# A change to a kernel

A Trainium2 kernel in Tile for eight cores. Each change is traced through the code before it is run; then its result is given, and at the end why.

## The inputs

From the reference program:

~~~python
D_MODEL = 2048
BATCH = 1
SEQ = 256
DEPTH = 1
CHUNK = 64
EPS = 1e-6
M_HEADS = 8
M_QK_DIM = 128
M_V_DIM = D_MODEL // M_HEADS
M_CONV = 4
M_QK = M_HEADS * M_QK_DIM
M_V = M_HEADS * M_V_DIM
A_HEADS = 32
A_KV_HEADS = 4
A_HEAD_DIM = D_MODEL // A_HEADS
A_Q = A_HEADS * A_HEAD_DIM
A_KV = A_KV_HEADS * A_HEAD_DIM
WINDOW = 128
WINDOW_CHUNKS = WINDOW // CHUNK
P_HEADS = 8
P_KEYS = 128
P_EXPERTS = P_KEYS * P_KEYS
P_TOPK = 16
P_QDIM = 256
P_HALF = P_QDIM // 2
P_TOKEN_BLOCK = 128
IN_SPLITS = (M_QK, M_QK, M_V, M_V, M_HEADS, M_HEADS, A_Q, A_KV, A_KV, D_MODEL, D_MODEL)
N_IN = M_QK * 2 + M_V * 2 + M_HEADS * 2 + A_Q + A_KV * 2 + D_MODEL * 2
kernel_name = "hybrid_mlstm_swa_sink_peer_block"
_drawn_inputs = setup_float32
def setup_float32(seed: int = 0) -> dict:
    key = jax.random.key(0)
    ks = jax.random.split(key, 20)
    f32 = jnp.float32
    L = DEPTH
    def nrm(k, shape, scale):
        return jax.random.normal(k, shape, f32) * scale
    return {
        'x': jax.random.normal(ks[0], (BATCH, SEQ, D_MODEL), f32),
        'norm1_w': 1.0 + nrm(ks[1], (L, D_MODEL), 0.02),
        'w_in': nrm(ks[2], (L, D_MODEL, N_IN), D_MODEL ** -0.5),
        'conv_w': nrm(ks[3], (L, M_CONV, 2 * M_QK), M_CONV ** -0.5),
        'b_igate': nrm(ks[4], (L, M_HEADS), 0.1),
        'b_fgate': 3.0 + 3.0 * jax.random.uniform(ks[5], (L, M_HEADS), f32),
        'mlstm_norm_w': 1.0 + nrm(ks[6], (L, M_V_DIM), 0.02),
        'q_norm_w': 1.0 + nrm(ks[7], (L, A_HEAD_DIM), 0.02),
        'k_norm_w': 1.0 + nrm(ks[8], (L, A_HEAD_DIM), 0.02),
        'sinks': nrm(ks[9], (L, A_HEADS), 0.5),
        'w_proj_m': nrm(ks[10], (L, M_V, D_MODEL), M_V ** -0.5),
        'w_proj_a': nrm(ks[11], (L, A_Q, D_MODEL), A_Q ** -0.5),
        'w_out': nrm(ks[12], (L, D_MODEL, D_MODEL), D_MODEL ** -0.5),
        'norm2_w': 1.0 + nrm(ks[13], (L, D_MODEL), 0.02),
        'w_peer_q': nrm(ks[14], (L, D_MODEL, P_HEADS * P_QDIM), D_MODEL ** -0.5),
        'sub_keys': nrm(ks[15], (L, 2, P_KEYS, P_HALF), P_HALF ** -0.5),
        'expert_u': nrm(ks[16], (L, P_EXPERTS, D_MODEL), D_MODEL ** -0.5),
        'expert_v': nrm(ks[17], (L, P_EXPERTS, D_MODEL), P_HEADS ** -0.5),
    }
def setup_float32(seed=0):
    import zlib
    import numpy as np
    out = dict(_drawn_inputs(seed))
    spreads = {}
    factors = {'b_igate': 64.0,
     'mlstm_norm_w': 10.242,
     'q_norm_w': 8.0,
     'k_norm_w': 7.537,
     'sinks': 8.0,
     'norm2_w': 8.895}
    for name, (base, spread) in spreads.items():
        noise = np.random.default_rng([zlib.crc32(name.encode()), seed]).standard_normal(out[name].shape)
        drawn = base * np.exp(spread * noise) if base else spread * noise
        out[name] = __import__('jax').numpy.asarray(drawn.astype(out[name].dtype))
    for name, factor in factors.items():
        out[name] = (out[name] * factor).astype(out[name].dtype)
    return out
def setup_inputs():
    return {k: jnp.asarray(v).astype(jnp.bfloat16) for k, v in setup_float32(0).items()}
~~~

## The kernel

This version passes the check below.

~~~python
from contextlib import ExitStack
from concourse import mybir
import concourse.bass as bass
ACT = mybir.ActivationFunctionType
ALU = mybir.AluOpType
AX = mybir.AxisListType
BF = mybir.dt.bfloat16
HF = mybir.dt.float16
F32 = mybir.dt.float32
U16 = mybir.dt.uint16
GROUPS = [list(range(8))]
EPS = 1e-6
KB = 1024
XS = 1.0 / 64
NL = 56
def input_shard_spec():
    ax = ("core_a", "core_b", "hbm")
    return {
        "expert_u": (None, ax, None),
        "expert_v": (None, ax, None),
        "w_proj_m": (None, None, ax),
        "w_proj_a": (None, None, ax),
        "w_peer_q": (None, None, ax),
        "sinks": (None, ax),
        "b_igate": (None, ax),
        "b_fgate": (None, ax),
    }
def kernel(tc, ins, outs):
    nc = tc.nc
    V, A, PE, PL, SP = nc.vector, nc.scalar, nc.tensor, nc.gpsimd, nc.sync
    out = outs[0]
    es = ExitStack()
    big = es.enter_context(tc.sbuf_pool(name="big", bufs=1))
    cst = es.enter_context(tc.sbuf_pool(name="cst", bufs=1))
    ptr = es.enter_context(tc.psum_pool(name="ptr", bufs=2))
    pmm = es.enter_context(tc.psum_pool(name="pmm", bufs=6))
    def at(shape, dt, kb, name):
        return big.tile(shape, dt, name=name, offset=int(kb * KB))
    cur = {"scr": 16 * KB}
    def scr(shape, dt, name, zone="scr"):
        n = 1
        for d in shape[1:]:
            n *= d
        n *= 4 if dt == F32 else 2
        n = (n + 31) // 32 * 32
        o = cur[zone]
        cur[zone] = o + n
        return big.tile(shape, dt, name=name, offset=o)
    def mm(name="mm", shape=(128, 512), dt=F32):
        return pmm.tile(list(shape), dt, name=name, tag="mm")
    def trt(shape, name="tr", dt=HF):
        return ptr.tile(list(shape), dt, name=name, tag="tr")
    ET = mybir.EngineType
    SYNC = mybir.DependencyInfo(mybir.DependencyClass.Sync, mybir.DependencyReason.DATA)
    def after(inst, dep):
        tc.add_manual_dep(getattr(inst, "ins", inst), getattr(dep, "ins", dep).name, SYNC, reason="load order")
        return inst
    pid = nc.partition_id()
    es.enter_context(tc.manual_schedule(engines={ET.PE, ET.Activation, ET.DVE, ET.SP, ET.Pool}))
    uT = [at([128, 8, 4, 32, 2], BF, 4 * j, f"uT{j}") for j in range(16)]
    us = {}
    wqk = at([128, 16, 256], BF, 64, "wqk")
    wvm = at([128, 16, 256], BF, 72, "wvm")
    wom = at([128, 16, 256], BF, 80, "wom")
    wqa = at([128, 16, 256], BF, 88, "wqa")
    wkv = at([128, 16, 144], BF, 96, "wkv")
    wg = [at([128, 16, 256], BF, 100.5, "wgm"), at([128, 16, 256], BF, 108.5, "wga")]
    xt = at([128, 2, 2048], BF, 128, "xt")
    xnT = at([128, 16, 256], HF, 136, "xnT")
    hall = [at([128, 8, 512], HF, 144, "hmall"), at([128, 8, 512], HF, 152, "haall")]
    wpj = [at([128, 16, 256], BF, 160, "wpm"), at([128, 16, 256], BF, 168.5, "wpa")]
    xown = cst.tile([128, 2, 256], BF, name="xown")
    ident = cst.tile([128, 128], BF, name="ident")
    idh = cst.tile([128, 128], HF, name="idh")
    identf = cst.tile([128, 128], F32, name="identf")
    onesf = cst.tile([128, 128], F32, name="onesf")
    tri = scr([128, 128], F32, "tri")
    io2 = cst.tile([128, 128, 2], HF, name="io2")
    io16 = cst.tile([128, 16], HF, name="io16")
    epst = cst.tile([128, 1], F32, name="epst")
    epsx = cst.tile([128, 1], F32, name="epsx")
    onesb = cst.tile([128, 128], BF, name="onesb")
    onesh = cst.tile([128, 128], HF, name="onesh")
    stg = scr([16, 128], BF, "stg")
    stgb = scr([16, 128], BF, "stgb")
    smol = cst.tile([128, 6], BF, name="smol")
    skn = scr([128, 2, 128], BF, "skn")
    zer = scr([128, 128], BF, "zer")
    V.memset(ident[:], 0.0)
    V.memset(zer[:], 0.0)
    V.memset(stgb[:], 0.0)
    V.memset(epst[:], EPS)
    V.memset(epsx[:], EPS * XS ** 2)
    V.memset(onesf[:], 1.0)
    V.memset(onesb[:], 1.0)
    V.memset(onesh[:], 1.0)
    xin = ins["x"][0].rearrange("(b p) d -> p b d", p=128)
    win = ins["w_in"][0].rearrange("(k p) c -> p k c", p=128)
    kp = lambda ap: ap.rearrange("(k p) c -> p k c", p=128)
    uin = ins["expert_u"][0].rearrange("(j p) d -> p j d", p=128)
    vin = ins["expert_v"][0].rearrange("(j p) d -> p j d", p=128)
    def uload(j, aa=range(4)):
        if j not in us:
            us[j] = at([128, 8, 512], BF, (117, 184.5, 176.5, 117, 184.5, 176.5, 117, 184.5)[j], f"us{j}")
        src = ins["expert_u"][0][256 * j:256 * j + 256, :].rearrange("(g y) (a d) -> a y g d", y=32, a=4)
        return [SP.dma_start(out=us[j][32 * a:32 * a + 32, :, :], in_=src[a]) for a in aa]
    def ut(j, hh=(0, 1)):
        for h in hh:
            V.transpose(out=uT[2 * j + h][:].rearrange("p b g y m -> p g b (y m)").bitcast(F32),
                        in_=us[j][:, 4 * h:4 * h + 4, :].bitcast(F32).rearrange("p g (b x) -> p g b x", x=32))
    SP.dma_start(out=xt[:, 0, :], in_=xin[:, 0, :])
    SP.dma_start(out=xt[:, 1, :], in_=xin[:, 1, :])
    A.preload_act_table_set("natural_log_exp_and_others")
    A.dma_start(out=stg[:], in_=ins["norm1_w"][0].rearrange("(k p) -> k p", p=128))
    A.dma_start(out=stgb[4:12, :], in_=ins["conv_w"][0].rearrange("j (a c) -> j a c", a=2)[:, :, bass.ds(pid * 128, 128)])
    A.dma_start(out=stgb[12:13, 0:64], in_=ins["q_norm_w"][0:1, :])
    A.dma_start(out=stgb[13:14, 0:64], in_=ins["k_norm_w"][0:1, :])
    PL.affine_select(out=ident[:], in_=ident[:], pattern=[[-1, 128]], compare_op=ALU.not_equal, fill=1.0, base=0, channel_multiplier=1)
    PL.dma_start(out=smol[:, 0:1], in_=ins["b_igate"][0].partition_broadcast(128))
    PL.dma_start(out=smol[:, 1:2], in_=ins["b_fgate"][0].partition_broadcast(128))
    PL.dma_start(out=smol[:, 2:6], in_=ins["sinks"][0].partition_broadcast(128))
    n2row = scr([1, 256], BF, "n2row")
    PL.dma_start(out=n2row[:].rearrange("o (a c) -> o a c", a=4), in_=ins["norm2_w"].rearrange("o (a r c) -> o a r c", a=4, r=8)[:, :, bass.ds(pid, 1), :].rearrange("o a r c -> o a (r c)"))
    PL.dma_start(out=stgb[2:4, :], in_=ins["mlstm_norm_w"][0].rearrange("(k p) -> k p", p=128))
    for h in range(2):
        SP.dma_start(out=wqa[:, 8 * h:8 * h + 8, :], in_=win[:, 8 * h:8 * h + 8, bass.ds(pid * 256 + 6160, 256)])
    SP.dma_start(out=wvm[:], in_=win[:, :, bass.ds(pid * 256 + 2048, 256)])
    kvh = pid // 2
    SP.dma_start(out=wkv[:, :, 0:16], in_=win[:, :, 6144:6160])
    SP.dma_start(out=wkv[:, :, 16:80], in_=win[:, :, bass.ds(kvh * 64 + 8208, 64)])
    SP.dma_start(out=wkv[:, :, 80:144], in_=win[:, :, bass.ds(kvh * 64 + 8464, 64)])
    SP.dma_start(out=wqk[:, :, 0:128], in_=win[:, :, bass.ds(pid * 128, 128)])
    SP.dma_start(out=wqk[:, :, 128:256], in_=win[:, :, bass.ds(pid * 128 + 1024, 128)])
    SP.dma_start(out=wom[:], in_=win[:, :, bass.ds(pid * 256 + 4096, 256)])
    SP.dma_start(out=wg[1][:], in_=win[:, :, bass.ds(pid * 256 + 10768, 256)])
    SP.dma_start(out=wg[0][:], in_=win[:, :, bass.ds(pid * 256 + 8720, 256)])
    SP.dma_start(out=skn[:], in_=ins["sub_keys"][0].rearrange("c k h -> k c h"))
    SP.dma_start(out=wpj[1][:], in_=kp(ins["w_proj_a"][0]))
    PL.affine_select(out=tri[:], in_=onesf[:], pattern=[[1, 128]], compare_op=ALU.is_ge, fill=0.0, base=0, channel_multiplier=-1)
    PL.iota(io2[:], pattern=[[1, 128], [0, 2]], base=0, channel_multiplier=0, allow_small_or_imprecise_dtypes=True)
    PL.iota(io16[:], pattern=[[1, 16]], base=0, channel_multiplier=0, allow_small_or_imprecise_dtypes=True)
    dmy = cst.tile([128, 8], F32, name="dmy")
    ss = cst.tile([128, 2, 2], F32, name="ss")
    sst = cst.tile([128, 2], F32, name="sst")
    lg = cst.tile([128, 2], F32, name="lg")
    rs1 = cst.tile([128, 2], F32, name="rs1")
    jnk = [[at([128, 1024], BF, 178.5 + 2 * b, f"jnk{b}") for b in range(2)], [at([128, 1024], BF, 182.5 + 2 * b, f"jnl{b}") for b in range(2)]]
    KG = ((0, 4, 1), (4, 7, 0), (7, 11, 1), (11, 13, 0), (13, 16, 1))
    NW = (30, 2, 3)
    vec = cst.tile([128, 32], F32, name="vec")
    wu = mm("wu")
    def warm(g):
        i0 = sum(NW[:g])
        for i in range(i0, i0 + NW[g]):
            PE.matmul(wu[:, 0:128], lhsT=ident[:], rhs=(ident if i == 0 else zer)[:], start=(i == 0), stop=(i == sum(NW) - 1))
    def xtrans(b):
        for (k0, k1, dv), t in zip(KG, xts):
            for k in range(k0, k1):
                PE.transpose(t[:, k - k0, b * 128:b * 128 + 128], xt[:, b, k * 128:k * 128 + 128], ident[:])
    def xevac(b):
        for (k0, k1, dv), t in zip(KG, xts):
            if dv:
                V.tensor_tensor(out=xnT[:, k0:k1, b * 128:b * 128 + 128], in0=t[:, 0:k1 - k0, b * 128:b * 128 + 128], in1=vec[:, k0:k1].unsqueeze(2).to_broadcast([128, k1 - k0, 128]), op=ALU.mult)
            else:
                for k in range(k0, k1):
                    A.mul(xnT[:, k, b * 128:b * 128 + 128], t[:, k - k0, b * 128:b * 128 + 128], vec[:, k:k + 1])
    warm(0)
    vt = trt([128, 16], "vt", BF)
    PE.transpose(vt[:], stg[:], ident[0:16, 0:16])
    V.tensor_scalar(out=vec[:, 0:16], in0=vt[:], scalar1=XS, scalar2=None, op0=ALU.mult)
    xts = [mm("xtr", (128, 4, 256), BF) for g in KG]
    xtrans(0)
    xevac(0)
    warm(1)
    xtrans(1)
    xevac(1)
    warm(2)
    V.tensor_copy(idh[:], ident[:])
    for b in range(2):
        A.activation(jnk[0][b][:], xt[:, b, 0:1024], ACT.Square, accum_out=ss[:, b, 0:1])
        V.scalar_tensor_tensor(out=jnk[1][b][:], in0=xt[:, b, 1024:2048], scalar=1.0, in1=xt[:, b, 1024:2048], op0=ALU.mult, op1=ALU.mult, accum_out=ss[:, b, 1:2])
    V.tensor_tensor(out=sst[:], in0=ss[:, :, 0], in1=ss[:, :, 1], op=ALU.add)
    A.activation(lg[:], sst[:], ACT.Ln, scale=XS ** 2 / 2048, bias=epsx[:])
    A.activation(rs1[:], lg[:], ACT.Exp, scale=-0.5)
    V.tensor_copy(identf[:], wu[:, 0:128])
    io1 = cst.tile([128, 16, 2], HF, name="io1")
    V.tensor_copy(io1[:], io2[:, bass.ds(pid * 16, 16), :])
    dgx = scr([128, 2, 128], HF, "dgx")
    for b in range(2):
        V.tensor_scalar(out=dgx[:, b, :], in0=idh[:], scalar1=rs1[:, b:b + 1], scalar2=None, op0=ALU.mult)
    epsb = cst.tile([128, 2], F32, name="epsb")
    hrs = cst.tile([128, 2], F32, name="hrs")
    V.tensor_scalar(out=epsb[:], in0=sst[:], scalar1=EPS * XS ** 2 / 2048, scalar2=EPS * EPS * XS ** 2, op0=ALU.mult, op1=ALU.add)
    V.tensor_scalar(out=hrs[:], in0=rs1[:], scalar1=0.5, scalar2=None, op0=ALU.mult)
    rbf = scr([128, 256], F32, "rbf")
    def nat(o, w, lo=0, n=128):
        for k in range(16):
            PE.matmul(o, lhsT=xnT[:, k, lo:lo + n], rhs=w[:, k, :], start=(k == 0), stop=(k == 15))
    def trn(o, w, c0):
        for k in range(16):
            PE.matmul(o, lhsT=w[:, k, c0:c0 + 128], rhs=xnT[:, k, :], start=(k == 0), stop=(k == 15))
    class Exchange:
        def __init__(self, *dsts):
            self.dsts = dsts
            self.cm = tc.collective(replica_groups=GROUPS, shared_outs=list(dsts), sems=len(dsts))
            self.cc = self.cm.__enter__()
            self.n = 0
            self.w = 0
            self.inc = []
        def trig(self, src, pat="R p f -> S p R f", a2a=False):
            i = self.n
            self.n += 1
            kw = {"rearrange": pat} if a2a else {"repeat": pat}
            self.inc.append(self.cc.remote_dma_broadcast_einops(self.dsts[i], src, remote_sem=self.cc.sems[i], **kw))
            return PL.memset(dmy[:], 0.0)
        def wait(self):
            i = self.w
            self.w += 1
            self.cc.wait_inc(self.cc.sems[i], self.inc[i], acquire=[self.dsts[i]])
            if self.w == len(self.dsts):
                self.cm.__exit__(None, None, None)
        def send(self, *a, **k):
            m = self.trig(*a, **k)
            self.wait()
            return m
    yall = [at([128, 8, 256], HF, 128 + 4 * m, f"yall{m}") for m in range(2)]
    xall = [at([128, 8, 256], BF, 56 + 4 * m, f"xall{m}") for m in range(2)]
    ssr = [cst.tile([128, 8, 1], F32, name=f"ssr{b}") for b in range(2)]
    iall = [cst.tile([128, 8, 48], HF, name=f"iall{b}") for b in range(2)]
    ex = Exchange(hall[1][:], hall[0][:], yall[0][:], yall[1][:], xall[0][:], ssr[0][:], xall[1][:], ssr[1][:], iall[0][:], iall[1][:])
    sg = [None, None]
    ggs = [None, None]
    def gate(z, m, mid=None):
        if m == 0:
            ggs[z] = mm("gg")
        gg = ggs[z]
        for k in range(16):
            if k == 6 and mid:
                mid()
            PE.matmul(gg[:, m * 256:m * 256 + 256], lhsT=wg[z][:, k, m * 128:m * 128 + 128], rhs=xnT[:, k, :], start=(k == 0), stop=(k == 15))
        if m == 1:
            s = at([128, 512], F32, 176.5 + 2 * z, f"sg{z}")
            sg[z] = s
    def gatef(z):
        s = sg[z]
        V.tensor_tensor(out=s[:].rearrange("p (m t) -> p m t", m=2), in0=ggs[z][:].rearrange("p (m t) -> p m t", m=2), in1=rbf[:].unsqueeze(1).to_broadcast([128, 2, 256]), op=ALU.mult)
        A.activation(s[:], s[:], ACT.Tanh, scale=0.5)
        V.tensor_scalar(out=s[:], in0=s[:], scalar1=1.0, scalar2=0.5, op0=ALU.add, op1=ALU.mult)
    for b in range(2):
        V.tensor_copy(xown[:, b, :].rearrange("p (a c) -> p a c", a=4), xt[:, b, :].rearrange("p (a r c) -> p a r c", a=4, r=8)[:, :, bass.ds(pid, 1), :].rearrange("p a r c -> p a (r c)"))
    qp = mm("qp")
    for h in range(2):
        for b in range(2):
            for k in range(8 * h, 8 * h + 8):
                PE.matmul(qp[:, b * 256:b * 256 + 256], lhsT=xnT[:, k, b * 128:b * 128 + 128], rhs=wqa[:, k, :], start=(k == 0 and b == 0), stop=(k == 15 and b == 1))
    sq = scr([128, 512], F32, "sq")
    A.activation(sq[:], qp[:], ACT.Square)
    n10 = cst.tile([128, 10], F32, name="n10")
    V.tensor_reduce(out=n10[:, 0:8], in_=sq[:].rearrange("p (a d) -> p a d", d=64), axis=AX.X, op=ALU.add)
    V.scalar_tensor_tensor(out=n10[:, 0:8].rearrange("p (b h) -> p b h", b=2), in0=n10[:, 0:8].rearrange("p (b h) -> p b h", b=2), scalar=1.0 / 64,
                           in1=epsb[:].unsqueeze(2).to_broadcast([128, 2, 4]), op0=ALU.mult, op1=ALU.add)
    A.activation(n10[:, 0:8], n10[:, 0:8], ACT.Ln)
    A.activation(n10[:, 0:8], n10[:, 0:8], ACT.Exp, scale=-0.5)
    qn = scr([128, 8, 64], HF, "qn")
    V.tensor_tensor(out=qn[:], in0=qp[:].rearrange("p (a d) -> p a d", d=64), in1=n10[:, 0:8].unsqueeze(2).to_broadcast([128, 8, 64]), op=ALU.mult)
    vau = scr([128, 2, 257], HF, "vau")
    V.memset(vau[:, :, 256:257], 1.0)
    vp = mm("vp")
    for b in range(2):
        nat(vp[:, b * 256:b * 256 + 256], wvm, b * 128)
    rp1 = trt([128, 256], "rp1", F32)
    PE.matmul(rp1[:], lhsT=onesh[:], rhs=dgx[:].rearrange("p b t -> p (b t)"), start=True, stop=True)
    V.tensor_copy(rbf[:], rp1[:])
    vt2 = trt([128, 20], "vt2", BF)
    PE.transpose(vt2[:, 0:16], stgb[:], ident[0:16, 0:16])
    for m in range(2):
        PE.transpose(vt2[:, 16 + 2 * m:17 + 2 * m], n2row[:].rearrange("o (q m) -> o m q", m=2)[:, m, :], ident[0:1, 0:1])
    V.tensor_copy(vec[:, 18:32], vt2[:, 2:16])
    V.tensor_copy(vec[:, 16:18], vt2[:, 16:20].rearrange("p (m o) -> p m o", o=2)[:, :, 0])
    kqs = cst.tile([64, 1], F32, name="kqs")
    V.scalar_tensor_tensor(out=kqs[:], in0=vec[0:64, 28:29], scalar=0.125, in1=vec[0:64, 29:30], op0=ALU.mult, op1=ALU.mult)
    mln = cst.tile([128, 2], F32, name="mln")
    V.tensor_scalar(out=mln[:], in0=vec[:, 18:20], scalar1=0.5, scalar2=None, op0=ALU.mult)
    cdg = at([128, 8, 128], BF, 176.5, "cdg")
    for j in range(8):
        V.tensor_scalar(out=cdg[:, j, :], in0=ident[:], scalar1=vec[:, 20 + 2 * (j % 4) + j // 4:21 + 2 * (j % 4) + j // 4], scalar2=None, op0=ALU.mult)
    nsk = cst.tile([128, 4], F32, name="nsk")
    V.tensor_scalar(out=nsk[:], in0=smol[:, 2:6], scalar1=-1.0, scalar2=None, op0=ALU.mult)
    kv = mm("kv")
    qt = trt([64, 4, 256], "qt")
    for c0, c1 in ((0, 80), (80, 144)):
        for b in range(2):
            nat(kv[:, b * 144 + c0:b * 144 + c1], wkv[:, :, c0:c1], b * 128)
        if c0 == 0:
            for h in range(4):
                for b in range(2):
                    PE.transpose(qt[:, h, b * 128:b * 128 + 128], qn[:, b * 4 + h, :], idh[:])
    qTa = scr([64, 4, 256], HF, "qTa")
    V.tensor_copy(qTa[:], qt[:])
    for b in range(2):
        A.mul(vau[:, b, 0:256], vp[:, b * 256:b * 256 + 256], rs1[:, b:b + 1])
    kvb = kv[:, 0:288].rearrange("p (b c) -> p b c", b=2)
    j4 = scr([128, 64], BF, "j4")
    for b in range(2):
        A.activation(j4[:], kv[:, b * 144 + 16:b * 144 + 80], ACT.Square, accum_out=n10[:, 8 + b:9 + b])
    gt = cst.tile([128, 2, 2], F32, name="gt")
    gr = cst.tile([128, 2, 2], F32, name="gr")
    for j in (1, 0):
        V.tensor_tensor(out=gr[:, j, :], in0=kvb[:, :, bass.ds(pid + 8 * j, 1)].rearrange("p b c -> p (b c)"), in1=rs1[:], op=ALU.mult)
    for j in (1, 0):
        V.tensor_scalar(out=gt[:, j, :], in0=gr[:, j, :], scalar1=smol[:, j:j + 1], scalar2=None, op0=ALU.add)
    fab = cst.tile([128, 2], F32, name="fab")
    V.scalar_tensor_tensor(out=fab[:], in0=gt[:, 1, :], scalar=-1.0, in1=gt[:, 1, :], op0=ALU.mult, op1=ALU.max)
    V.scalar_tensor_tensor(out=n10[:, 8:10], in0=n10[:, 8:10], scalar=1.0 / 64, in1=epsb[:], op0=ALU.mult, op1=ALU.add)
    A.activation(fab[:], fab[:], ACT.Exp, scale=-1.0)
    A.activation(fab[:], fab[:], ACT.Ln, bias=1.0)
    A.activation(n10[:, 8:10], n10[:, 8:10], ACT.Ln)
    A.activation(n10[:, 8:10], n10[:, 8:10], ACT.Exp, scale=-0.5)
    lf = cst.tile([128, 2], F32, name="lf")
    V.scalar_tensor_tensor(out=lf[:], in0=gt[:, 1, :], scalar=0.0, in1=fab[:], op0=ALU.min, op1=ALU.subtract)
    kn = scr([128, 2, 64], HF, "kn")
    for b in range(2):
        V.tensor_scalar(out=kn[:, b, :], in0=kv[:, b * 144 + 16:b * 144 + 80], scalar1=n10[:, 8 + b:9 + b], scalar2=None, op0=ALU.mult)
    vd = scr([128, 3, 2, 64], HF, "vd")
    for j, b, d0, d1, s0 in ((0, 0, 0, 128, 0), (1, 0, 0, 64, 64), (1, 1, 64, 128, 0), (2, 1, 0, 128, 0)):
        s1 = s0 + d1 - d0
        A.mul(vd[d0:d1, j, :, :], kv[s0:s1, b * 144 + 80:b * 144 + 144].unsqueeze(1).to_broadcast([d1 - d0, 2, 64]), rs1[s0:s1, b:b + 1])
    A.preload_act_table_set("exp_and_others")
    far = mm("far")
    qk = mm("qk")
    trn(qk[:, 0:256], wqk, 0)
    PE.matmul(far[:, 0:1], lhsT=tri[:], rhs=lf[:, 0:1], start=True, stop=True)
    PE.matmul(far[:, 1:2], lhsT=onesf[:], rhs=lf[:, 0:1], start=True, stop=False)
    PE.matmul(far[:, 1:2], lhsT=tri[:], rhs=lf[:, 1:2], start=False, stop=True)
    kt = trt([64, 256], "kt")
    for b in range(2):
        PE.transpose(kt[:, b * 128:b * 128 + 128], kn[:, b, :], idh[:])
    Fs = cst.tile([128, 2], F32, name="Fs")
    V.tensor_copy(Fs[:], far[:, 0:2])
    av = cst.tile([128, 2], F32, name="av")
    V.tensor_tensor(out=av[:], in0=gt[:, 0, :], in1=Fs[:], op=ALU.subtract)
    kTa = scr([64, 256], HF, "kTa")
    V.tensor_scalar(out=kTa[:], in0=kt[:], scalar1=kqs[:], scalar2=None, op0=ALU.mult)
    trn(qk[:, 256:512], wqk, 128)
    for b in range(2):
        PE.transpose(far[0:1, 2 + b * 128:130 + b * 128], av[:, b:b + 1], identf[:])
    cin = scr([128, 2, 259], HF, "cin")
    V.memset(cin[:, :, 0:3], 0.0)
    V.tensor_tensor(out=cin[:, :, 3:259], in0=qk[:].rearrange("p (a t) -> p a t", a=2), in1=rbf[:].unsqueeze(1).to_broadcast([128, 2, 256]), op=ALU.mult)
    Mb = mm("Mb")
    pes = []
    Ls = [mm("Lp") for b in range(2)]
    for b in range(2):
        L = Ls[b][:].rearrange("p (h s) -> p h s", h=4)
        for h in range(4):
            if b == 0:
                PE.matmul(L[:, h, :], lhsT=qTa[:, h, 0:128], rhs=kTa[:, 0:128], start=True, stop=True)
            else:
                PE.matmul(L[0:64, h, :], lhsT=qTa[:, h, 128:192], rhs=kTa[:, 64:192], start=True, stop=True)
                PE.matmul(L[64:128, h, :], lhsT=qTa[:, h, 192:256], rhs=kTa[:, 128:256], start=True, stop=True)
    cv = mm("cv")
    for a in range(2):
        for j in range(4):
            PE.matmul(cv[:, a * 256:a * 256 + 256], lhsT=cdg[:, 4 * a + j, :], rhs=cin[:, a, j:j + 256], start=(j == 0), stop=(j == 3))
    op_ = mm("op")
    nat(op_[:, 0:256], wom, 0)
    for b in range(2):
        L = Ls[b][:].rearrange("p (h s) -> p h s", h=4)
        if b == 0:
            V.memset(L[0:64, :, 64:128], -1e30)
        mx = scr([128, 4], F32, f"mx{b}")
        V.tensor_reduce(out=mx[:], in_=L, axis=AX.X, op=ALU.max)
        V.scalar_tensor_tensor(out=mx[:], in0=mx[:], scalar=-1.0, in1=nsk[:], op0=ALU.mult, op1=ALU.min)
        se = scr([128, 4], F32, f"se{b}")
        V.tensor_tensor(out=se[:], in0=smol[:, 2:6], in1=mx[:], op=ALU.add)
        pe = scr([128, 4, 128], HF, f"pe{b}")
        zz = scr([128, 4], F32, f"zz{b}")
        for h in range(4):
            A.activation(pe[:, h, :], L[:, h, :], ACT.Exp, bias=mx[:, h:h + 1], accum_out=zz[:, h:h + 1])
        A.activation(se[:], se[:], ACT.Exp)
        pes.append((pe, zz, se))
    th = scr([128, 512], F32, "th")
    A.activation(th[:], cv[:], ACT.Tanh, scale=0.5)
    arow = scr([1, 256], F32, "arow")
    V.tensor_copy(arow[:], far[0:1, 2:258])
    mrow = scr([1, 256], F32, "mrow")
    V.tensor_tensor_scan(out=mrow[:], data0=arow[:], data1=arow[:], initial=0.0, op0=ALU.max, op1=ALU.max)
    for b in range(2):
        pe, zz, se = pes[b]
        V.tensor_tensor(out=zz[:], in0=zz[:], in1=se[:], op=ALU.add)
        V.reciprocal(zz[:], zz[:])
        for h in range(4):
            V.tensor_scalar(out=pe[:, h, :], in0=pe[:, h, :], scalar1=zz[:, h:h + 1], scalar2=None, op0=ALU.mult)
    qkT = scr([128, 512], HF, "qkT")
    V.scalar_tensor_tensor(out=qkT[:], in0=th[:], scalar=1.0, in1=cv[:], op0=ALU.add, op1=ALU.mult)
    PE.matmul(Mb[:, 0:256], lhsT=onesf[0:1, :], rhs=mrow[:], start=True, stop=True)
    for b in range(2):
        PE.matmul(Mb[:, 384 + b:385 + b], lhsT=mrow[:, b * 128:b * 128 + 128], rhs=onesf[0:1, 0:1], start=True, stop=True)
    flo = cst.tile([128, 2], F32, name="flo")
    V.scalar_tensor_tensor(out=flo[:], in0=Mb[:, 384:386], scalar=-1.0, in1=Fs[:], op0=ALU.mult, op1=ALU.subtract)
    V.tensor_scalar(out=flo[:], in0=flo[:], scalar1=20.0, scalar2=None, op0=ALU.min)
    A.activation(flo[:], flo[:], ACT.Exp)
    DT = scr([128, 384], F32, "DT")
    A.activation(DT[:, 0:256], Mb[:, 0:256], ACT.Exp, scale=-1.0, bias=av[:, 0:1])
    A.activation(DT[:, 256:384], Mb[:, 128:256], ACT.Exp, scale=-1.0, bias=av[:, 1:2])
    for c in (0, 256):
        PL.affine_select(out=DT[:, c:c + 128], in_=DT[:, c:c + 128], pattern=[[1, 128]], compare_op=ALU.is_ge, fill=0.0, base=0, channel_multiplier=-1)
    nat(op_[:, 256:512], wom, 128)
    hT = [scr([128, 512], HF, "hmT"), scr([128, 512], HF, "haT")]
    pTs = []
    for b in range(2):
        pe = pes[b][0]
        pt = trt([128, 4, 128], "pt")
        for h in range(4):
            PE.transpose(pt[:, h, :], pe[:, h, :], idh[:])
        pT = scr([128, 4, 128], HF, f"pT{b}")
        V.tensor_copy(pT[:], pt[:])
        pTs.append(pT)
    so = scr([128, 512], F32, "so")
    for b in range(2):
        A.activation(so[:, b * 256:b * 256 + 256], op_[:, b * 256:b * 256 + 256], ACT.Tanh, scale=hrs[:, b:b + 1])
    gate(1, 0)
    Sp = mm("Sp")
    PE.matmul(Sp[:, 0:256], lhsT=qkT[:, 256:384], rhs=qkT[:, 0:256], start=True, stop=True)
    PE.matmul(Sp[:, 256:384], lhsT=qkT[:, 384:512], rhs=qkT[:, 128:256], start=True, stop=True)
    PT = scr([128, 384], HF, "PT")
    V.scalar_tensor_tensor(out=PT[:], in0=Sp[:, 0:384], scalar=0.25 * 128 ** -0.5, in1=DT[:], op0=ALU.mult, op1=ALU.mult)
    for b in range(2):
        pT = pTs[b]
        Op = mm("Op")
        O = Op[:].rearrange("p (h t) -> p h t", h=4)
        if b == 0:
            PE.matmul(Op[:], lhsT=vd[:, 0, :, :], rhs=pT[:], start=True, stop=True)
        else:
            PE.matmul(O[:, :, 0:64], lhsT=vd[:, 1, :, :], rhs=pT[:, :, 0:64], start=True, stop=True)
            PE.matmul(O[:, :, 64:128], lhsT=vd[:, 2, :, :], rhs=pT[:, :, 64:128], start=True, stop=True)
        for e in range(2):
            eng = V.tensor_copy if e else A.copy
            eng(hT[1][e * 64:e * 64 + 64, :].rearrange("p (j t) -> p j t", j=2)[:, :, b * 128:b * 128 + 128],
                Op[e * 64:e * 64 + 64, :].rearrange("p (j e t) -> p j e t", j=2, e=2)[:, :, e, :])
    ha_mark = ex.send(hT[1][:])
    A.preload_act_table_set("natural_log_exp_and_others")
    V.tensor_scalar(out=so[:], in0=so[:], scalar1=1.0, scalar2=None, op0=ALU.add)
    hn = scr([128, 512], HF, "hn")
    st4 = cst.tile([128, 2, 4], F32, name="st4")
    nps = [mm("np_") for b in range(2)]
    def outs_m():
        for b in range(2):
            PE.matmul(nps[b][:, 0:257], lhsT=PT[:, b * 128:b * 128 + 128], rhs=vau[:, 0, :], start=True, stop=(b == 0))
            if b == 1:
                PE.matmul(nps[b][:, 0:257], lhsT=PT[:, 256:384], rhs=vau[:, 1, :], start=False, stop=True)
    gate(1, 1, outs_m)
    for b in range(2):
        np_ = nps[b]
        j3 = scr([128, 256], BF, f"j3{b}")
        A.activation(j3[:], np_[:, 0:256], ACT.Square, scale=1.0 / 16, accum_out=st4[:, b, 0:1])
        V.tensor_copy(st4[:, b, 1:2], np_[:, 256:257])
    V.scalar_tensor_tensor(out=st4[:, :, 1:2], in0=st4[:, :, 1:2], scalar=-1.0, in1=st4[:, :, 1:2], op0=ALU.mult, op1=ALU.max)
    V.tensor_tensor(out=st4[:, :, 1:2], in0=st4[:, :, 1:2], in1=flo[:].unsqueeze(2), op=ALU.max)
    V.scalar_tensor_tensor(out=st4[:, :, 2:3], in0=st4[:, :, 1:2], scalar=EPS, in1=st4[:, :, 1:2], op0=ALU.mult, op1=ALU.mult)
    V.scalar_tensor_tensor(out=st4[:, :, 2:3], in0=st4[:, :, 2:3], scalar=1e-18, in1=st4[:, :, 0:1], op0=ALU.max, op1=ALU.add)
    A.activation(st4[:, :, 3:4], st4[:, :, 2:3], ACT.Ln)
    A.activation(st4[:, :, 3:4], st4[:, :, 3:4], ACT.Exp, scale=-0.5)
    for b in range(2):
        V.scalar_tensor_tensor(out=hn[:, b * 256:b * 256 + 256], in0=nps[b][:, 0:256], scalar=st4[:, b, 3:4], in1=so[:, b * 256:b * 256 + 256], op0=ALU.mult, op1=ALU.mult)
    wo = at([128, 16, 256], BF, 64, "wo")
    wpq = at([128, 16, 256], BF, 72, "wpq")
    def woload(a):
        return SP.dma_start(out=wo[:, :, 64 * a:64 * a + 64], in_=kp(ins["w_out"][0])[:, :, bass.ds(pid * 64 + 512 * a, 64)])
    def wpqload(a):
        src = ins["w_peer_q"][0].rearrange("(a r x m) c -> a x r (m c)", a=4, r=8, m=2)
        return SP.dma_start(out=wpq[32 * a:32 * a + 32, :, :].rearrange("x (r m) c -> x r (m c)", m=2), in_=src[a])
    SP.dma_start(out=wpj[0][:], in_=kp(ins["w_proj_m"][0]))
    woload(0)
    woload(1)
    selm = cst.tile([128, 2, 8 * (64 - NL)], BF, name="selm")
    V.memset(selm[:], 0.0)
    for m in range(2):
        V.tensor_copy(selm[:, m, bass.ds(pid * (64 - NL), 64 - NL)].rearrange("p (x m) -> p m x", m=2)[:, m, :], ident[:, 96 + NL // 2:128])
    def mid():
        ht = trt([128, 2, 256], "ht")
        for j in range(2):
            for b in range(2):
                PE.transpose(ht[:, j, b * 128:b * 128 + 128], hn[:, b * 256 + j * 128:b * 256 + j * 128 + 128], idh[:])
        for j in range(2):
            V.tensor_scalar(out=hT[0][:, j * 256:j * 256 + 256], in0=ht[:, j, :], scalar1=mln[:, j:j + 1], scalar2=None, op0=ALU.mult)
    A.preload_act_table_set("exp_and_others")
    gate(0, 0)
    mid()
    hm_mark = ex.send(hT[0][:])
    gatef(1)
    gate(0, 1)
    gatef(0)
    A.preload_act_table_set("natural_log_exp_and_others")
    skT = cst.tile([128, 2, 128], F32, name="skT")
    st_ = trt([128, 2, 128], "st_", BF)
    for c in range(2):
        PE.transpose(st_[:, c, :], skn[:, c, :], ident[:])
    V.tensor_copy(skT[:], st_[:])
    after(woload(2), hm_mark)
    woload(3)
    wpqload(0)
    uload(0, range(1))
    wpqload(1)
    yT = [at([128, 256], HF, 126 + 0.5 * b, f"yT{b}") for b in range(2)]
    yb = [at([128, 512], F32, 180.5, "yb0"), at([128, 512], F32, 182.5, "yb1")]
    mt = lambda ap: ap.rearrange("p (m t) -> p m t", m=2)
    for z in (1, 0):
        for b in range(2):
            zs = [mm("zp", (128, 128)) for m in range(2)]
            for m in range(2):
                for k in range(16):
                    PE.matmul(zs[m][:], lhsT=wpj[z][:, k, m * 128:m * 128 + 128],
                              rhs=hall[z][:, k // 2, (k % 2) * 256 + b * 128:(k % 2) * 256 + b * 128 + 128], start=(k == 0), stop=(k == 15))
                c = slice(b * 256 + m * 128, b * 256 + m * 128 + 128)
                V.tensor_tensor(out=yb[z][:, c], in0=zs[m][:], in1=sg[z][:, m * 256 + b * 128:m * 256 + b * 128 + 128], op=ALU.mult)
                if z == 0:
                    V.tensor_tensor(out=yT[b][:, m * 128:m * 128 + 128], in0=yb[0][:, c], in1=yb[1][:, c], op=ALU.add)
            if z == 0:
                y_mark = ex.send(yT[b][:])
                after(wpqload(2 + b), y_mark)
    vt_ = [None] * 16
    def vload(j):
        vt_[j] = at([128, 2048], BF, 64 + 4 * j, f"v{j}")
        return SP.dma_start(out=vt_[j][:], in_=vin[:, j, :])
    msg = [at([128, 256], BF, 127 + 0.5 * b, f"msg{b}") for b in range(2)]
    sso = [cst.tile([128, 1], F32, name=f"sso{b}") for b in range(2)]
    ssx = cst.tile([128, 2], F32, name="ssx")
    rs2 = cst.tile([128, 2], F32, name="rs2")
    x2s = at([128, 512], BF, 168.5, "x2s")
    x2b = cst.tile([128, 512], BF, name="x2b")
    x2r = cst.tile([128, 2, 256], BF, name="x2r")
    rb = cst.tile([128, 256], BF, name="rb")
    qf = at([128, 512], F32, 170.5, "qf")
    xs = at([128, 16, 256], HF, 136, "xs")
    sc1 = at([128, 256], F32, 125, "sc1")
    xps = [None, None]
    scs = [None, None]
    def stage3(b, m):
        if m == 0:
            xps[b] = mm("xp", (128, 256))
        o = xps[b][:, m * 128:m * 128 + 128]
        PE.matmul(o, lhsT=xown[:, b, :].rearrange("p (q m) -> p m q", m=2)[:, m, :], rhs=ident[:], start=True, stop=False)
        for k in range(16):
            PE.matmul(o, lhsT=wo[:, k, :].rearrange("p (q m) -> p m q", m=2)[:, m, :], rhs=yall[b][:, k // 2, (k % 2) * 128:(k % 2) * 128 + 128], start=False, stop=(k == 15))
    def sendx(b):
        V.tensor_tensor(out=mt(msg[b][:]), in0=mt(xps[b][:]), in1=vec[:, 16:18].unsqueeze(2).to_broadcast([128, 2, 128]), op=ALU.mult)
        return ex.trig(msg[b][:])
    def sumsq2(b, mid=None):
        c = slice(b * 256, b * 256 + 256)
        A.activation(x2s[:, c], xps[b][:], ACT.Square)
        if mid:
            mid()
        sp2 = trt([128, 2], "sp2", F32)
        for m in range(2):
            PE.matmul(sp2[:, 0:1], lhsT=x2s[:, b * 256 + m * 128:b * 256 + m * 128 + 128], rhs=onesb[:, 0:1], start=(m == 0), stop=(m == 1))
        A.copy(sso[b][:], sp2[:, 0:1])
        A.copy(x2b[:, c], xps[b][:])
        return ex.trig(sso[b][:])
    def resid(b):
        xrt = trt([128, 256], "xrt", BF)
        for m in range(2):
            PE.transpose(xrt[:, m * 128:m * 128 + 128], x2b[:, b * 256 + m * 128:b * 256 + m * 128 + 128], ident[:])
        A.copy(x2r[:, b, :].rearrange("p (q m) -> p m q", m=2), mt(xrt[:]))
    qqs = [None, None]
    def query(b, m):
        if m == 0:
            qqs[b] = mm("qq", (128, 256))
        for k in range(16):
            PE.matmul(qqs[b][:, m * 128:m * 128 + 128], lhsT=wpq[:, k, m * 128:m * 128 + 128], rhs=xall[b][:, k // 2, (k % 2) * 128:(k % 2) * 128 + 128], start=(k == 0), stop=(k == 15))
    def queryf(b):
        A.copy(qf[:, b * 256:b * 256 + 256], qqs[b][:])
    dgs = [None, None]
    def scale_a(b):
        V.tensor_reduce(out=ssx[:, b:b + 1], in_=ssr[b][:].rearrange("p r o -> p (r o)"), axis=AX.X, op=ALU.add)
        A.activation(rs2[:, b:b + 1], ssx[:, b:b + 1], ACT.Ln, scale=1.0 / 2048, bias=epst[:])
        A.activation(rs2[:, b:b + 1], rs2[:, b:b + 1], ACT.Exp, scale=-0.5)
    def scale_b(b, mid=None):
        dgs[b] = at([128, 128], BF, 173.5 + 0.5 * b, f"dg{b}")
        V.tensor_scalar(out=dgs[b][:], in0=ident[:], scalar1=rs2[:, b:b + 1], scalar2=None, op0=ALU.mult)
        rp = trt([128, 128], "rp", F32)
        PE.matmul(rp[:], lhsT=onesb[:], rhs=dgs[b][:], start=True, stop=True)
        V.tensor_copy(rb[:, b * 128:b * 128 + 128], rp[:])
        if mid:
            mid()
        for q in range(2):
            V.tensor_tensor(out=xs[:, 8 * q:8 * q + 8, b * 128:b * 128 + 128], in0=xall[b][:, 4 * q:4 * q + 4, :].rearrange("p r (j t) -> p (r j) t", j=2),
                            in1=rb[:, b * 128:b * 128 + 128].unsqueeze(1).to_broadcast([128, 8, 128]), op=ALU.mult)
    def scores(b):
        scs[b] = mm("sc")
        for c in range(2):
            PE.matmul(scs[b][:, c * 128:c * 128 + 128], lhsT=qf[:, b * 256 + c * 128:b * 256 + c * 128 + 128], rhs=skT[:, c, :], start=True, stop=True)
        if b:
            A.copy(sc1[:], scs[1][:, 0:256])
    def metered(f, j, n=2):
        d = f(j)
        d = d if isinstance(d, list) else [d]
        after(d[0], hist[-n])
        hist.append(d[-1])
    stage3(0, 0)
    stage3(0, 1)
    x_mark = sendx(0)
    after(uload(0, range(1, 3))[0], x_mark)
    sumsq2(0, lambda: stage3(1, 0))
    stage3(1, 1)
    x_mark = sendx(1)
    after(uload(0, range(3, 4))[0], x_mark)
    ex.wait()
    x_mark = sumsq2(1, lambda: query(0, 0))
    ex.wait()
    scale_a(0)
    scale_b(0)
    after(uload(1)[0], x_mark)
    hist = [x_mark] * 3
    metered(uload, 2)
    query(0, 1)
    resid(0)
    queryf(0)
    ex.wait()
    ex.wait()
    scale_a(1)
    query(1, 0)
    scale_b(1, lambda: ut(0))
    scores(0)
    query(1, 1)
    queryf(1)
    resid(1)
    v16 = cst.tile([128, 2, 2, 16], F32, name="v16")
    i16 = cst.tile([128, 2, 2, 16], U16, name="i16")
    l16 = cst.tile([128, 2, 2, 16], HF, name="l16")
    bst = cst.tile([128, 2, 16], F32, name="bst")
    pos = cst.tile([128, 2, 16], U16, name="pos")
    pab = cst.tile([128, 2, 2, 16], U16, name="pab")
    pabf = cst.tile([128, 2, 2, 16], HF, name="pabf")
    msg2 = [cst.tile([128, 3, 16], HF, name=f"msg2{b}") for b in range(2)]
    tk = {}
    def topk_a(b):
        s = [(sc1 if b else scs[0])[:, c * 128:c * 128 + 128] for c in range(2)]
        s2 = [at([128, 128], F32, 128 + 0.5 * (2 * b + c), f"s2_{b}{c}") for c in range(2)]
        for c in range(2):
            V.max(v16[:, b, c, 0:8], s[c])
        for c in range(2):
            V.match_replace(s2[c][:], v16[:, b, c, 0:8], s[c], -1e30)
        for c in range(2):
            V.max(v16[:, b, c, 8:16], s2[c][:])
        cd = at([128, 16, 16], F32, 130 + b, f"cd{b}")
        V.tensor_tensor(out=cd[:], in0=v16[:, b, 0, :].unsqueeze(2).to_broadcast([128, 16, 16]), in1=v16[:, b, 1, :].unsqueeze(1).to_broadcast([128, 16, 16]), op=ALU.add)
        cdf = cd[:].rearrange("p a b -> p (a b)")
        tk[b] = (s, s2, cdf)
    def topk_b(b):
        s, s2, cdf = tk[b]
        V.max_index(i16[:, b, 0, 0:8], v16[:, b, 0, 0:8], s[0])
        V.max(bst[:, b, 0:8], cdf)
        V.max_index(i16[:, b, 1, 0:8], v16[:, b, 1, 0:8], s[1])
        cd2 = at([128, 256], F32, 132 + b, f"cd2_{b}")
        V.match_replace(cd2[:], bst[:, b, 0:8], cdf, -1e30)
        V.max_index(i16[:, b, 0, 8:16], v16[:, b, 0, 8:16], s2[0][:])
        V.max(bst[:, b, 8:16], cd2[:])
        V.max_index(i16[:, b, 1, 8:16], v16[:, b, 1, 8:16], s2[1][:])
        V.max_index(pos[:, b, 0:8], bst[:, b, 0:8], cdf)
        V.max_index(pos[:, b, 8:16], bst[:, b, 8:16], cd2[:])
        V.tensor_copy(l16[:, b, :, :], i16[:, b, :, :])
        nm = cst.tile([128, 1], F32, name=f"nm{b}")
        V.scalar_tensor_tensor(out=nm[:], in0=bst[:, b, 0:1], scalar=-1.0, in1=rs2[:, b:b + 1], op0=ALU.mult, op1=ALU.mult)
        ge = cst.tile([128, 16], F32, name=f"ge{b}")
        gz = cst.tile([128, 1], F32, name=f"gz{b}")
        A.activation(ge[:], bst[:, b, :], ACT.Exp, scale=rs2[:, b:b + 1], bias=nm[:], accum_out=gz[:])
        A.preload_act_table_set("gelu_and_others")
        V.tensor_scalar(out=pab[:, b, 0, :], in0=pos[:, b, :], scalar1=4, scalar2=None, op0=ALU.logical_shift_right)
        V.tensor_scalar(out=pab[:, b, 1, :], in0=pos[:, b, :], scalar1=15, scalar2=None, op0=ALU.bitwise_and)
        V.tensor_copy(pabf[:, b, :, :], pab[:, b, :, :])
        eq = at([128, 2, 16, 16], HF, 134 + b, f"eq{b}")
        V.tensor_tensor(out=eq[:], in0=pabf[:, b, :, :].unsqueeze(3).to_broadcast([128, 2, 16, 16]),
                        in1=io16[:].unsqueeze(1).unsqueeze(1).to_broadcast([128, 2, 16, 16]), op=ALU.is_equal)
        V.tensor_tensor(out=eq[:], in0=eq[:], in1=l16[:, b, :, :].unsqueeze(2).to_broadcast([128, 2, 16, 16]), op=ALU.mult)
        with nc.allow_low_precision("integers below 128 are exact in float16"):
            V.tensor_reduce(out=msg2[b][:, 0:2, :], in_=eq[:], axis=AX.X, op=ALU.add)
        V.reciprocal(gz[:], gz[:])
        V.tensor_scalar(out=msg2[b][:, 2, :], in0=ge[:], scalar1=gz[:], scalar2=None, op0=ALU.mult)
        return ex.send(msg2[b][:].rearrange("p q k -> p (q k)"))
    def topk(b):
        topk_a(b)
        topk_b(b)
    GA = at([128, 16, 256], HF, 144, "GA")
    P = [at([128, 16, 128], HF, 152 + 4 * b, f"P{b}") for b in range(2)]
    Gs = [at([128, 16, 128], HF, 160 + 4 * b, f"Gs{b}") for b in range(2)]
    O1 = [at([128, 64, 16, 2], HF, 128 + 4 * b, f"O1_{b}") for b in range(2)]
    idx = [cst.tile([128, 3, 128], HF, name=f"idx{b}") for b in range(2)]
    pend = {}
    def upair(jp, mid=None, t0=0, t1=256, mid2=None):
        if jp not in ups:
            ups[jp] = mm("up")
        for jj in range(2):
            if jj and mid:
                mid()
            for k in range(16):
                if jj and k == 4 and mid2:
                    mid2()
                PE.matmul(ups[jp][:, jj * 256 + t0:jj * 256 + t1], lhsT=uT[2 * jp + jj][:, k // 2, :, :, k % 2].rearrange("p g y -> p (g y)"), rhs=xs[:, k, t0:t1], start=(k == 0), stop=(k == 15))
    ups = {}
    def gelu(jp):
        up = ups[jp]
        A.activation(GA[:, 2 * jp:2 * jp + 2, :].rearrange("p a t -> p (a t)"), up[:], ACT.Gelu)
    irs = {}
    def routea(b):
        irs[b] = cst.tile([128, 3, 8, 16], HF, name=f"ir{b}")
        A.copy(irs[b][:], iall[b][:].rearrange("p r (g k) -> p g r k", k=16))
    def routeb(b):
        ir = irs[b]
        it = trt([128, 3, 128], "it")
        for q in range(3):
            PE.transpose(it[:, q, :], ir[:, q, :, :].rearrange("p r k -> p (r k)"), idh[:])
        A.copy(idx[b][:], it[:])
    def oneh1(b):
        V.tensor_tensor(out=O1[b][:], in0=idx[b][:, 0, :].rearrange("p (a b) -> p a b", b=2).unsqueeze(2).to_broadcast([128, 64, 16, 2]),
                         in1=io1[:].unsqueeze(1).to_broadcast([128, 64, 16, 2]), op=ALU.is_equal)
        gb = idx[b][:, 2, :].rearrange("p (a b) -> p a b", b=2).unsqueeze(2).to_broadcast([128, 64, 16, 2])
        if b:
            for eng, lo, hi in ((V, 0, 32), (PL, 32, 64)):
                eng.tensor_tensor(out=O1[b][:, lo:hi], in0=O1[b][:, lo:hi], in1=gb[:, lo:hi], op=ALU.mult)
        else:
            PL.tensor_tensor(out=O1[b][:], in0=O1[b][:], in1=gb, op=ALU.mult)
    def onehot(g):
        b, t0 = g // 4, (g % 4) * 32
        O2 = at([128, 16, 128, 2], HF, 168.5 + 8 * (g % 3), f"O2_{g}")
        V.tensor_tensor(out=O2[:], in0=idx[b][:, 1, t0:t0 + 32].rearrange("p (a b) -> p a b", b=2).unsqueeze(2).to_broadcast([128, 16, 128, 2]),
                        in1=io2[:].unsqueeze(1).to_broadcast([128, 16, 128, 2]), op=ALU.is_equal)
        pend[g] = O2
    def gmat(g):
        b, t0 = g // 4, (g % 4) * 32
        Gp = mm("Gp")
        for t in range(32):
            PE.matmul(Gp[:, t * 16:t * 16 + 16], lhsT=pend[g][:, t // 2, :, t % 2], rhs=O1[b][:, (t0 + t) // 2, :, t % 2], start=True, stop=True)
        A.copy(Gs[b][:, :, t0:t0 + 32], Gp[:].rearrange("p (t i) -> p i t", i=16))
    def pmul(b, c):
        V.tensor_tensor(out=P[b][:, 4 * c:4 * c + 4, :], in0=Gs[b][:, 4 * c:4 * c + 4, :], in1=GA[:, 4 * c:4 * c + 4, b * 128:b * 128 + 128], op=ALU.mult)
    upair(0, lambda: scores(1), 0, 128)
    metered(uload, 3)
    ut(1)
    metered(uload, 4)
    upair(0, None, 128, 256)
    ut(2)
    metered(vload, 0)
    metered(uload, 5)
    upair(1)
    topk_a(0)
    ut(3)
    gelu(0)
    i_mark = topk_b(0)
    gelu(1)
    upair(2)
    metered(vload, 1)
    after(uload(6)[0], i_mark)
    hist.append(i_mark)
    for j in range(2, 6):
        metered(vload, j, 3)
    ut(4)
    gelu(2)
    upair(3)
    routea(0)
    gelu(3)
    upair(4, lambda: routeb(0))
    ut(5)
    metered(uload, 7)
    for j in range(6, 13):
        metered(vload, j, 3)
    gelu(4)
    oneh1(0)
    onehot(0)
    upair(5)
    gelu(5)
    ut(6)
    gmat(0)
    onehot(1)
    upair(6, lambda: gmat(1))
    gelu(6)
    ut(7)
    for j in range(13, 16):
        metered(vload, j, 2)
    onehot(2)
    onehot(3)
    topk_a(1)
    upair(7, lambda: gmat(2), mid2=lambda: gmat(3))
    for c in range(3):
        pmul(0, c)
    gelu(7)
    fin = at([128, 2, 256], BF, 189.5, "fin")
    fall = at([128, 4, 8, 64], BF, 0, "fall")
    f10 = at([128, 2, 8, 64], BF, 4, "f10")
    f12 = at([128, 8, 64], BF, 6, "f12")
    f13 = at([128, 8, NL], BF, 7, "f13")
    fl = at([128, 8, 8 * (64 - NL)], BF, 8, "fl")
    rcv = {(b, i): at([128, 8, 64], BF, 16 + 4 * b + i, f"rcv{b}{i}") for b in range(2) for i in range(4) if (b, i) != (1, 3)}
    rcv[1, 3] = at([128, 8, NL], BF, 23, "rcv13")
    fxd = [rcv[0, i][:] for i in range(4)] + [fall[:], rcv[1, 0][:], rcv[1, 1][:], f10[:], rcv[1, 2][:], f12[:], rcv[1, 3][:], fl[:], f13[:]]
    odt = out[0].rearrange("(b p) d -> b p d", p=128)
    oar = out[0].rearrange("(b p) (a r c) -> b a p r c", p=128, a=4, r=8)
    def vchunk(b, i, n=64):
        op2 = mm("op2")
        for e in range(16):
            PE.matmul(op2[:, 0:8 * n], lhsT=P[b][:, e, :], rhs=vt_[e][:, i * 512:i * 512 + 512].rearrange("p (r c) -> p r c", r=8)[:, :, 0:n], start=(e == 0), stop=(e == 15))
        vout(b, i, op2, n)
    evs = {}
    def vevac(b, i, op2, n=64):
        evs[b, i] = at([128, 8, n], BF, 184.5 + (b * 4 + i) % 4, f"ev{b}{i}")
        A.copy(evs[b, i][:], op2[:, 0:8 * n].rearrange("p (s c) -> p s c", s=8))
    def vsend(b, i):
        fx.trig(evs[b, i][:], "R p S f -> S p R f", True)
    def vout(b, i, op2, n=64):
        vevac(b, i, op2, n)
        vsend(b, i)
    def evac0(i):
        vevac(0, i, ops[i])
    def vlast():
        n = 64 - NL
        op2 = mm("op2", (128, 8 * n))
        for m in range(2):
            PE.matmul(op2[:], lhsT=x2b[:, 256 + m * 128:256 + m * 128 + 128], rhs=selm[:, m, :], start=(m == 0), stop=False)
        for e in range(16):
            PE.matmul(op2[:], lhsT=P[1][:, e, :], rhs=vt_[e][:, 1536:2048].rearrange("p (r c) -> p r c", r=8)[:, :, NL:64], start=False, stop=(e == 15))
        evl = at([128, 8 * n], BF, 24, "evl")
        A.copy(evl[:], op2[:])
        fx.trig(evl[:])
    ops = []
    def vpart(e):
        for i in range(4):
            PE.matmul(ops[i][:], lhsT=P[0][:, e, :], rhs=vt_[e][:, i * 512:i * 512 + 512], start=(e == 0), stop=(e == 15))
    def vsum(b, i, n=64):
        fx.wait()
        rc = rcv[b, i][:]
        fs = at([128, n], F32, 188.5 + 0.25 * ((b * 4 + i) % 2), f"fs{b}{i}")
        V.tensor_reduce(out=fs[:], in_=rc.rearrange("p r c -> p c r"), axis=AX.X, op=ALU.add)
        V.tensor_tensor(out=fin[:, b, i * 64:i * 64 + n], in0=fs[:], in1=x2r[:, b, i * 64:i * 64 + n], op=ALU.add)
    def fin_send(b, a0, a1):
        fx.trig(fin[:, b, a0 * 64:a1 * 64].rearrange("p (a c) -> p a c", c=64), "R p a c -> S p a R c")
    def emit(b, a0, a1, f):
        fx.wait()
        SP.dma_start(out=odt[b][:, a0 * 512:a1 * 512], in_=f[:].rearrange("p a r c -> p (a r c)") if a1 - a0 > 1 else f[:].rearrange("p r c -> p (r c)"))
    ops += [mm("op2") for i in range(4)]
    for e in range(7):
        vpart(e)
    topk_b(1)
    pmul(0, 3)
    fx = Exchange(*fxd)
    routea(1)
    routeb(1)
    oneh1(1)
    onehot(4)
    for e in range(7, 11):
        vpart(e)
    gmat(4)
    onehot(5)
    vpart(11)
    vpart(12)
    gmat(5)
    onehot(6)
    vpart(13)
    gmat(6)
    onehot(7)
    vpart(14)
    gmat(7)
    for c in range(4):
        pmul(1, c)
    vpart(15)
    for i in range(4):
        evac0(i)
    for i in range(4):
        vsend(0, i)
    for i in range(4):
        vsum(0, i)
    fin_send(0, 0, 4)
    vchunk(1, 0)
    emit(0, 0, 4, fall)
    vsum(1, 0)
    vchunk(1, 1)
    vsum(1, 1)
    fin_send(1, 0, 2)
    vchunk(1, 2)
    emit(1, 0, 2, f10)
    vsum(1, 2)
    fx.trig(fin[:, 1, 128:192])
    vchunk(1, 3, NL)
    emit(1, 2, 3, f12)
    vlast()
    vsum(1, 3, NL)
    fx.wait()
    fx.trig(fin[:, 1, 192:192 + NL])
    fo = at([128, 8 * (64 - NL)], BF, 26, "fo")
    with nc.allow_low_precision("float32 sum rounded once to the output type"):
        V.tensor_reduce(out=fo[:], in_=fl[:].rearrange("p s c -> p c s"), axis=AX.X, op=ALU.add)
    A.dma_start(out=oar[1, 3][:, :, NL:64], in_=fo[:].rearrange("p (r c) -> p r c", r=8))
    fx.wait()
    SP.dma_start(out=oar[1, 3][:, :, 0:NL], in_=f13[:])
    es.close()
~~~

## The check

Each version is built for the chip and then run in the instruction-level simulator with its race detector on. The run must end, and the outputs must be finite and agree with the reference within bounds. A version can fail by a data race, a semaphore race, a deadlock, NaN or inf, wrong values, a read of memory that it has not written, or a refusal by the build. The simulator fills memory that was never written with NaN and refuses most reads of bytes that still belong to an earlier tile. Tile gives a tile its slot at its first write; tiles of one tag take their slots in the order in which the code first writes them, while other ready work may be reordered; a deadlock over slots is found when the kernel is built.

## Change 1, to the kernel above

~~~diff
--- before.py
+++ after.py
@@ -636,14 +636,14 @@
     tk = {}
     def topk_a(b):
         s = [(sc1 if b else scs[0])[:, c * 128:c * 128 + 128] for c in range(2)]
-        s2 = [at([128, 128], F32, 128 + 0.5 * (2 * b + c), f"s2_{b}{c}") for c in range(2)]
+        s2 = [at([128, 128], F32, (126 if b else 128) + 0.5 * c, f"s2_{b}{c}") for c in range(2)]
         for c in range(2):
             V.max(v16[:, b, c, 0:8], s[c])
         for c in range(2):
             V.match_replace(s2[c][:], v16[:, b, c, 0:8], s[c], -1e30)
         for c in range(2):
             V.max(v16[:, b, c, 8:16], s2[c][:])
-        cd = at([128, 16, 16], F32, 130 + b, f"cd{b}")
+        cd = at([128, 16, 16], F32, 127 if b else 130, f"cd{b}")
         V.tensor_tensor(out=cd[:], in0=v16[:, b, 0, :].unsqueeze(2).to_broadcast([128, 16, 16]), in1=v16[:, b, 1, :].unsqueeze(1).to_broadcast([128, 16, 16]), op=ALU.add)
         cdf = cd[:].rearrange("p a b -> p (a b)")
         tk[b] = (s, s2, cdf)
@@ -752,6 +752,7 @@
     metered(vload, 1)
     after(uload(6)[0], i_mark)
     hist.append(i_mark)
+    uload(7)
     for j in range(2, 6):
         metered(vload, j, 3)
     ut(4)
@@ -761,7 +762,6 @@
     gelu(3)
     upair(4, lambda: routeb(0))
     ut(5)
-    metered(uload, 7)
     for j in range(6, 13):
         metered(vload, j, 3)
     gelu(4)
@@ -775,7 +775,7 @@
     upair(6, lambda: gmat(1))
     gelu(6)
     ut(7)
-    for j in range(13, 16):
+    for j in range(13, 15):
         metered(vload, j, 2)
     onehot(2)
     onehot(3)
@@ -840,6 +840,7 @@
     for e in range(7):
         vpart(e)
     topk_b(1)
+    metered(vload, 15, 2)
     pmul(0, 3)
     fx = Exchange(*fxd)
     routea(1)
@@ -880,8 +881,8 @@
     vsum(1, 2)
     fx.trig(fin[:, 1, 128:192])
     vchunk(1, 3, NL)
+    vlast()
     emit(1, 2, 3, f12)
-    vlast()
     vsum(1, 3, NL)
     fx.wait()
     fx.trig(fin[:, 1, 192:192 + NL])
~~~

### Trace

1. The diff, hunk by hunk:
 - `topk_a`: for b=1, `s2_10`/`s2_11` move from 129/129.5 KB to 126/126.5 KB, and `cd1` from 131 to 127 KB. For b=0 the offsets stay 128, 128.5 and 130.
 - `uload(7)` moves ahead of `vload` 2..5, outside `metered`; its old place after `ut(5)` goes.
 - The loop of loads now ends at 14, and `metered(vload, 15, 2)` follows `topk_b(1)`.
 - `vlast()` goes before `emit(1, 2, 3, f12)`.

2. Sizes at the new offsets. `s2_1c` is 128*4 = 512 B, so the pair covers 126..127 KB. `cd1` is 256*4 = 1 KB, 127..128. `sc1` is 256*4 = 1 KB at 125..126, and `s[c]` reads it while `s2_1c` is written: they touch only at 126. `us6` covers 117..125, v14 120..124. The b=0 tiles are unchanged.

3. Who held 126..128 before? `yT` (512 B each at 126, 126.5) and `msg` (127, 127.5). Their only readers are `ex.send(yT[b][:])` and `ex.trig(msg[b][:])`, traced long before `topk_a(1)`. Could a remote send still be reading them? They are ordinary tiles of the same pool, and a release depends on every accessor, so `match_replace` into `s2_10` waits for the send. `hT`, another send source, is likewise overwritten by `uT` tiles.

4. Who takes 126..128 next? v15, at 64+60 = 124..128. Its overlaps are `us6` (last read in `ut(6)`), `sc1`, `s2_1c` and `cd1`. `topk_b(1)` reads `s[0]`, `s[1]`, `s2[0]`, `s2[1]` and `cdf`; all those lines now precede `metered(vload, 15, 2)`. With v15 left at its old place, before `topk_a(1)`, `s2_10` would have been first written after v15; the move removes that conflict. `topk_a(1)` writes before v15, and the load waits for DVE's last `max_index`.

5. Does v15 arrive before use? `vpart(e)` runs 0..6 before `topk_b(1)`, then 7..14, and `vpart(15)` comes after `pmul(1, c)`. Its read of `vt_[15]` is traced after the load, so a RAW dependency holds PE. `vt_[15]` is also set in Python by then. Its `hist[-2]` is the v13 load: an earlier SP instruction, so no cycle.

6. Does moving `s2_1` out of `O1_0` (128..132) lose a needed wait? Formerly `s2_10` had to wait for `gmat(3)`; now nothing shared remains. `cd2_1` at 133 and `eq1` at 135 sit in `O1_1` (132..136), whose first write, `oneh1(1)`, follows `topk_b(1)`. Closed by that order.

7. `uload(7)`: offset 184.5, 8 KB. The predecessor there is `us4`, read by `ut(4)`, which is now traced later. Is this an overwrite or a deadlock? `us4` is released only after all its accessors, `ut(4)` included, so SP's first DMA into `us7` stalls until `ut(4)` ends, with v2..v5 behind it. Does `ut(4)` need anything behind that stall? It reads `us4`, loaded earlier on SP, and writes `uT8`/`uT9` at 32..40, whose old scratch tiles are done. DVE work before it is `ut(3)` and `topk_b(0)`: `us3` was loaded earlier, and the scores come from PE. `uload(6)` waits for `i_mark`, a Pool memset after the `msg2[0]` send, which also needs nothing from v2 on. PE before that needs uT0..uT7 only. No cycle.

8. The missing `hist` entry: with hist ending u5, v1, i_mark, the loads v2, v3, v4 wait on u5, v1, i_mark; v5 on v2; v6 now on v3; v13 on v11; v14 on v12. Every target is earlier. `ut(7)` reads `us7` after its four DMAs, 32 partitions each, and `O2_2` at 184.5 is written after `ut(7)`.

9. `vlast()` ahead of `emit`. The `trig` indices follow `fxd`: rcv0x 0..3, fall 4, rcv10 5, rcv11 6, f10 7, rcv12 8, f12 9, rcv13 10, fl 11, f13 12. `vchunk(1, 3, NL)` still takes 10, `vlast` 11, the final trigger 12. The waits stay 9 for `emit`, 10 for `vsum(1, 3, NL)`, 11, 12. Each wait still follows its own trigger; trigger 11 merely passes wait 9.

10. Its PSUM and data: `emit` takes no PSUM, so the six "mm" slots are claimed in the same order. `evl` (128 B at 24 KB) lies over finished `uT6`, beside `rcv13` ending before 24. The zero-selection matmuls use `start` only on the first, in one bank. Nothing fails here.

11. Weighing: no fault was found. The riskiest new access is the early `us7` write over `us4`, closed by the release that depends on `ut(4)`, which needs nothing queued behind it; next is v15 over `cd1`, closed by `topk_b(1)` preceding the load. A pass is expected; the residual risk is an unseen build rule on the head-of-queue stall.

Verdict before the run: it passes the check (chance of passing: 88 in 100).

### Result

The version passed the check.

## Why change 1 passed

A near version deadlocked:

~~~text
concourse.bass_interp.DeadlockException: Deadlock detected!
Tile v15_1735 (needed by I-1736, InstDMACopy from kernel.py::525) is waiting for a slot of tag 'offset=126976 bytes=4096 bufs=1 align_bytes=32' of pool 'big' (bufs=1); live tiles on the bytes of that tag's free slots: sc1_1043.
If tiles on the same bytes must be live at the same time, give one of them other bytes, for example with offset= or a larger ring window.
Core 0, ins I-1745, InstMatchReplace from kernel.py::643 deadlocked waiting for instruction I-1736, InstDMACopy from kernel.py::525 to start in instruction I-1745
[cut]
~~~

From that version to this one:

~~~diff
--- before.py
+++ after.py
@@ -776,5 +776,5 @@
     gelu(6)
     ut(7)
-    for j in range(13, 16):
+    for j in range(13, 15):
         metered(vload, j, 2)
     onehot(2)
@@ -841,4 +841,5 @@
         vpart(e)
     topk_b(1)
+    metered(vload, 15, 2)
     pmul(0, 3)
     fx = Exchange(*fxd)
~~~

The code's most fragile spot is v15. `vt_[j] = at([128, 2048], BF, 64 + 4 * j, f"v{j}")` puts it at 124 to 128 KB for j = 15. That covers `sc1` (125 to 126), and after the change also `s2_10`, `s2_11` (126 to 127) and `cd1` (127 to 128).

The rule, given under "The check" and confirmed by the message, is that a tile takes its bytes at its first write, which must wait until earlier live tiles there are released. `sc1` is released only after the `max_index` reads in `topk_b(1)`.

In the near version the v15 load stood in `for j in range(13, 16):`, before `topk_a(1)`. The message gives both halves. v15 at offset 126976 (124 KB) waits on live `sc1_1043`, and I-1745, an InstMatchReplace, waits for I-1736, the v15 copy, to start. On one in-order DVE queue the reads that free `sc1` come behind that match_replace, so the cycle closes.

Ending the loop before 15 and placing `metered(vload, 15, 2)` after `topk_b(1)` puts every access of those tiles before the load. `vpart(15)`, the first reader of v15, comes later still.

In the kernel before the change the early load was harmless: `s2_10` lay at 129 KB and `cd1` at 131, so no DVE write waited for v15.

On a chip. No chip run of this version is shown, and a pass in the simulator leaves that open.

The trace in hindsight. Step 4 decided it: it named the conflict of v15 with `s2_10` and the move that removes it, and the near version's message confirms it.

Slips, none affecting the result. Step 4, "the load waits for DVE's last `max_index`": the last one reads `cd2`, at 133 KB; the last reader of v15's bytes is `V.max_index(pos[:, b, 0:8], bst[:, b, 0:8], cdf)`. Step 7, "needs uT0..uT7 only": before `ut(4)` PE runs `upair(0)` to `upair(2)`, uT0 to uT5; `upair(3)` comes after. Step 10, "zero-selection matmuls": `selm` also holds columns of `ident`.

Step 11 ranked `us7` above v15, though v15 was the place where the near version broke. The pass settles its build doubt on the head-of-queue stall. Step 3's send-source release rests on Tile's tracking.

To carry over. When scratch tiles are moved onto the bytes of a later load, check that the load is issued after the last read of every tile there; an earlier load that waits for one such tile can block the write of another.
